# A change to a kernel

A Trainium2 kernel in raw Bass. Each change is traced through the code before it is run; then its result is given, and at the end why.

## The inputs

From the reference program:

~~~python
D_MODEL = 1024
BATCH = 1
SEQ = 1024
DEPTH = 1
CHUNK = 64
D_MIX = D_MODEL
GLA_W = D_MIX // 2
GLA_HEADS = 4
GLA_DV = GLA_W // GLA_HEADS
GLA_DK = GLA_DV // 2
GLA_QK_W = GLA_HEADS * GLA_DK
GLA_GATE_RANK = 16
GLA_GATE_TAU = 16.0
HGRN_W = D_MIX // 4
HGRN_HEADS = 4
HGRN_DV = HGRN_W // HGRN_HEADS
HGRN_DK = 64
HGRN_QK_W = HGRN_HEADS * HGRN_DK
SB_W = D_MIX - GLA_W - HGRN_W
SB_HEADS = 4
SB_DH = SB_W // SB_HEADS
SB_BLOCK = 128
IN_WIDTHS = (GLA_QK_W, GLA_QK_W, GLA_W, GLA_GATE_RANK, GLA_W,
             HGRN_QK_W, HGRN_QK_W, HGRN_W, HGRN_W,
             SB_W, SB_W, SB_W, SB_W)
D_IN = sum(IN_WIDTHS)
EPS = 1e-6
ROPE_THETA = 500000.0
Q_BLOCK = 128
A_HEADS = 8
A_KV_HEADS = 2
A_HEAD_DIM = 64
A_ROT_DIM = A_HEAD_DIM // 4
IDX_HEADS = 8
IDX_DIM = 64
IDX_ROT_DIM = IDX_DIM // 4
INDEX_TOPK_MAX = 256
B_HEADS = 8
B_Q_RANK = 256
B_KV_RANK = 128
B_NOPE_DIM = 64
B_ROPE_DIM = 32
B_V_DIM = 64
D_FF = 2816
CONV_WIDTH = 3
A_Q_W = A_HEADS * A_HEAD_DIM
def setup_inputs(seed=0):
    out = dict(first_inputs(seed))
    for name, value in second_inputs(seed + 1).items():
        if name != "x":
            out[name + "_2"] = value
    return out
def setup_inputs(seed=0):
    import zlib
    import numpy as np
    out = dict(_drawn_inputs(seed))
    spreads = {}
    factors = {'b_ada': 2.772,
     'b_gla_gate': 5.941,
     'gla_norm_w': 2.953,
     'hgrn_norm_w': 3.839,
     'norm_mix_g_2': 6.475,
     'idx_k_norm_g_2': 8.0,
     'q_a_norm_g_2': 8.0,
     'kv_a_norm_g_2': 8.0,
     'norm_ffn_g_2': 3.757,
     'conv_b_2': 7.852,
     'norm_final_g_2': 2.847}
    for name, (base, spread) in spreads.items():
        noise = np.random.default_rng([zlib.crc32(name.encode()), seed]).standard_normal(out[name].shape)
        drawn = base * np.exp(spread * noise) if base else spread * noise
        out[name] = __import__('jax').numpy.asarray(drawn.astype(out[name].dtype))
    for name, factor in factors.items():
        out[name] = (out[name] * factor).astype(out[name].dtype)
    return out
~~~

## The kernel

This version passes the check below. Parts that the changes do not touch are left out, as marked.

~~~python
import math
import numpy as np
import concourse.bass as bass
from concourse import mybir
F32 = mybir.dt.float32
F32R = mybir.dt.float32r
U32 = mybir.dt.uint32
I32 = mybir.dt.int32
ALU = mybir.AluOpType
ACT = mybir.ActivationFunctionType
AX = mybir.AxisListType
P = 128
T = 1024
NT = T // P
D = 1024
KB = D // P
W512 = 512
# ... lines 18 to 32 left out
class Steps:
    def __init__(self, k, name):
        self.sem, self.n = k.sem(name), 0
    def mark(self, ins):
        ins.then_inc(self.sem, 1)
        self.n += 1
        return self.n
class Weights:
    RING = 2
    def __init__(self, nc, place):
        self.slot = [place(f"weights_{i}", [P, KB * W512], 8 + 16 * i) for i in range(self.RING)]
        self.landed = [nc.alloc_semaphore(name=f"weights_landed_{i}") for i in range(self.RING)]
        self.freed = {}
        self.chunks = []
        self.issued = 0
        self.count = [0] * self.RING
        self.need = []
# ... lines 50 to 52 left out
    def view(self, n):
        _, blocks, width = self.chunks[n]
        return self.slot[n % self.RING][:, 0:blocks * width].rearrange("p (k n) -> p k n", n=width)
# ... lines 56 to 59 left out
        for at, src, width in self.chunks[n][0]:
# ... lines 61 to 67 left out
    def wait(self, pe, n):
        pe.wait_ge(self.landed[n % self.RING], self.need[n])
class Kernel:
    def __init__(self, nc):
        self.nc, self.own, self.cleared = nc, [], []
    def sem(self, name):
        self.own.append(self.nc.alloc_semaphore(name=name))
        return self.own[-1]
    def kept_sem(self, name):
        return self.nc.alloc_semaphore(name=name)
    def end_stage(self):
        for sem in self.cleared:
            self.nc.release_semaphore(sem)
        for sem in self.own:
            self.nc.gpsimd.sem_clear(sem)
        self.own, self.cleared = [], self.own
def plan(nc, k):
    def place(name, shape, kb, dt=F32):
        return nc.alloc_sbuf_tensor_at(name, shape, dt, offset=SBUF_BASE + int(kb * 1024))
    k.place = place
# ... lines 88 to 95 left out
    k.hT = place("hT", [P, KB, T], 40)
    k.keep = place("keep", [P, T], 208)
    k.oT = place("mixed_outT", [P, KB, T], 72)
    k.banks = nc.alloc_psum_tensor("banks", [P, 8, W512], F32)
    w = k.w
    cols = lambda a, lo, hi: a[:, lo:hi]
# ... lines 102 to 109 left out
    k.c_out = [w.add([(0, cols(k.w_out[0], h * 512, h * 512 + 512), 512)], KB, 512) for h in range(2)]
    k.c_aq = w.add([(0, cols(w_in2, AQ, AK), 512)], KB, 512)
    k.c_akv = w.add([(0, cols(w_in2, AK, IQ), 256)], KB, 256)
    k.c_iq = w.add([(0, cols(w_in2, IQ, IK), 512)], KB, 512)
    k.c_mix = w.add([(0, cols(w_in2, IK, GTA), GTA - IK)], KB, GTA - IK)
# ... lines 115 to 117 left out
    k.c_out2 = [w.add([(0, cols(k.w_out_2[0], h * 512, h * 512 + 512), 512)], KB, 512) for h in range(2)]
# ... lines 119 to 124 left out
class NormTranspose:
    def __init__(self, nc, k, name, x, scratch, out=None):
        self.nc, self.k, self.x, self.scratch, self.bank0 = nc, k, x, scratch, 0
        self.out = x if out is None else out
        self.squares = k.small[:, 0:8]
        self.rms = k.small[:, 8:16]
        self.rstd = k.small[:, 16:24]
        self.root = k.small[:, 24:32]
        s = lambda n: k.sem(f"{name}_{n}")
        self.summed, self.mean, self.rooted, self.inverted = s("summed"), s("mean"), s("rooted"), s("inverted")
        self.divided, self.turned, self.by_act, self.by_dve = s("divided"), s("turned"), s("stored_act"), s("stored_dve")
# ... lines 136 to 142 stand in the diff
    def dve_stats(self, dve):
        dve.wait_ge(self.summed, NT)
# ... lines 145 to 163 left out
    def store(self, eng, g):
        for i in range(NT):
            j = 2 * i + g
            eng.wait_ge(self.turned, j + 1)
            src = self.k.banks[:, self.bank0 + j % 4, :].rearrange("p (b t) -> p b t", t=P)
            dst = self.k.hT[:, 4 * g:4 * g + 4, i * P:(i + 1) * P]
            if g:
# ... lines 171 to 189 stand in the diff
    with nc.Block() as block:
        @block.sync
        def _(sp):
            for h in range(2):
                sp.dma_start(x[:, 4 * h:4 * h + 4, :], xd[4 * h:4 * h + 4].rearrange("i p d -> p i d")).then_inc(x_in[h], 16)
# ... lines 195 to 209 stand in the diff
            pool.affine_select(out=k.strict[:, :], in_=k.strict[:, :], compare_op=ALU.is_gt, fill=0.0, base=0,
                               pattern=[[-1, P]], channel_multiplier=1).then_inc(built, 1)
            for l in range(7):
# ... lines 213 to 218 left out
                pool.affine_select(out=v, in_=v, compare_op=ALU.is_ge, fill=0.0, base=0,
                                   pattern=[[-2 * h, nb], [0, h]], channel_multiplier=1).then_inc(pool_step.sem, 1)
                n += 1
                pool.wait_ge(pool_step.sem, n)
                pool.affine_select(out=v, in_=v, compare_op=ALU.is_ge, fill=0.0, base=h - 1,
                                   pattern=[[2 * h, nb], [0, h]], channel_multiplier=-1).then_inc(built, 1)
        @block.scalar
# ... lines 226 to 235 stand in the diff
            act.wait_ge(norm.by_act, NT)
            for b in range(0, KB, 2):
                nc.scalar.activation(k.hT[:, b, :], k.hT[:, b, :], ACT.Identity, bias=k.shiftcol[:, b:b + 1],
                                     scale=k.scalecol[:, b:b + 1]).then_inc(hmod, 1)
        @block.tensor
# ... lines 241 to 268 stand in the diff
            nc.vector.scalar_tensor_tensor(out=k.scalecol[:, :], in0=k.banks[:, 4, 8:16], scalar=1.0, in1=bcol[:, 8:16],
                                           op0=ALU.add, op1=ALU.add).then_inc(cols_done, 1)
            dve.wait_ge(cols_done, 2)
            dve.wait_ge(norm.by_act, NT)
            dve.wait_ge(norm.by_dve, NT)
# ... lines 274 to 285 stand in the diff
        self.nth = []
        count = {"act": 0, "dve": 0}
        for job in jobs:
            count[job["by"]] += 1
            self.nth.append(count[job["by"]])
            k.w.freed[job["chunk"]] = (self.done, len(self.nth))
        self.count = count
    def bank(self, j):
        return self.k.banks[:, j % self.nb, :]
    def pe_jobs(self, pe, lo, hi):
        k, w = self.k, self.k.w
# ... lines 297 to 310 stand in the diff
                else:
                    c, h = job["col"], job["half"]
                    ins = self.nc.tensor.matmul(self.bank(j), wv[:, b, c:c + P], src[:, b, h * 512:(h + 1) * 512],
                                                start=(b == 0), stop=(b == KB - 1))
            ins.then_inc(self.done, 1)
def feature_jobs(chunk, col, dest, how="copy", by=None):
    return [dict(chunk=chunk, kind="features", col=col, half=h, dest=dest, how=how,
                 by=by or ("act" if h == 0 else "dve")) for h in range(2)]
# ... lines 319 to 324 stand in the diff
    if how == "silu":
        return nc.scalar.activation(out, src, ACT.Silu)
    if how == "sigmoid":
        return nc.scalar.activation(out, src, ACT.Sigmoid)
    return nc.scalar.activation(out, src, ACT.Copy, scale=float(how))
# ... lines 330 to 337 left out
def run_stores(nc, proj, eng, who):
    for j, job in enumerate(proj.jobs):
        if job["by"] != who:
            continue
        width = job["width"] if job["kind"] == "tokens" else 512
        eng.wait_ge(proj.done, j + 1)
        store = store_act if who == "act" else store_dve
        store(nc, job_out(job), proj.bank(j)[:, 0:width], job["how"]).then_inc(proj.stored[who], 1)
class Mixer:
    def __init__(self, k, name, dv):
        p = k.place
        self.name, self.dv = name, dv
        self.qT = p(f"{name}_qT", [P, 2, T], 104)
        self.kT = p(f"{name}_kT", [P, 2, T], 112)
        self.bT = p(f"{name}_bT", [P, 2, T], 120)
        self.v = p(f"{name}_v", [P, NT, 4 * dv], 128)
        self.g = p(f"{name}_g", [P, NT, 4 * dv], 144)
        self.t0 = p(f"{name}_t0", [P, 2, T], 160)
        self.t1 = p(f"{name}_t1", [P, 2, T], 168)
        self.t2 = p(f"{name}_t2", [P, 2, T], 176)
        self.keep = k.keep
        self.gain = p(f"{name}_gain", [P, dv], 6)
# ... lines 360 to 370 left out
def stage_gla_projection(nc, k):
# ... lines 372 to 377 left out
    jobs = []
# ... lines 379 to 384 left out
    proj = Projection(nc, k, "gla_proj", jobs, banks=6)
# ... lines 386 to 391 stand in the diff
            k.w.load_up_to(sp, k.c_qfb + 1)
        @block.gpsimd
        def _(pool):
            n = Steps(k, "pool_step2")
            c = n.mark(pool.memset(m.keep[:, :], 1.0))
            pool.wait_ge(n.sem, c)
            pool.memset(m.keep[:, :].rearrange("p (i t) -> p i t", t=P)[:, :, 0:1], 0.0).then_inc(d.sem, 1)
        d.n += 1
        @block.scalar
        def _(act):
            act.dma_start(lra_w[:, :, :], k.w_in[0][:, LRA:GA].rearrange("(k p) n -> p k n", p=P)).then_inc(vec_in, 16)
            act.dma_start(gate2[:, :], k.w_gla_gate2[0]).then_inc(vec_in, 16)
# ... lines 404 to 411 left out
        def _(pe):
# ... lines 413 to 420 left out
            for g in range(2):
                if g:
                    proj.pe_jobs(pe, 8, 16)
                    pe.wait_ge(z_st, 2)
                for h in range(2):
# ... lines 426 to 431 stand in the diff
                for h in range(2):
# ... lines 433 to 435 left out
            dve.wait_ge(vec_in, 64)
            run_stores_range(nc, proj, dve, "dve", 0, 8)
# ... lines 438 to 443 stand in the diff
                                                      op0=ALU.max, op1=ALU.add))
            dve.wait_ge(d.sem, n)
# ... lines 446 to 451 stand in the diff
        if job["by"] != who:
            continue
        width = job["width"] if job["kind"] == "tokens" else 512
        eng.wait_ge(proj.done, j + 1)
        store = store_act if who == "act" else store_dve
        store(nc, job_out(job), proj.bank(j)[:, 0:width], job["how"]).then_inc(proj.stored[who], 1)
def stage_hgrn_projection(nc, k):
    m = k.hgrn = Mixer(k, "hgrn", 64)
    lg, ex, tot, pr, lb, om = (k.small[:, c:c + 2] for c in (66, 68, 70, 72, 74, 76))
    jobs = []
# ... lines 462 to 467 left out
    proj = Projection(nc, k, "hgrn_proj", jobs)
    vec_in = k.sem("hgrn_vec_in")
# ... lines 470 to 524 left out
def stage_gated_attention(nc, k, m, first_block):
# ... lines 526 to 530 left out
    O = p(f"{nm}_out", [P, NT, 2 * dv], 184)
# ... lines 532 to 548 left out
    o_mm, o_st, turned, t_st = sname("o_product"), sname("o_stored"), sname("o_turned"), sname("oT_stored")
    squares, gained, rec0 = sname("squares"), sname("gate_gained"), sname("state_head0")
    dn, an, an_o = Steps(k, f"{nm}_dve_norm"), Steps(k, f"{nm}_act_norm"), Steps(k, f"{nm}_act_out")
    bank = lambda b: k.banks[:, b, :]
# ... lines 553 to 818 left out
    jobs = []
# ... lines 820 to 826 left out
    proj = Projection(nc, k, "stick_proj", jobs)
# ... lines 828 to 846 left out
def stage_stick_attention(nc, k):
    p = k.place
    A = p("sb_rest", [P, 2, T], 136)
# ... lines 850 to 853 left out
    ones = p("ones", [P, P], 220)
# ... lines 855 to 863 left out
    x_in = k.kept_sem("x_again")
# ... lines 865 to 871 left out
    with nc.Block() as block:
# ... lines 873 to 939 left out
        def _(dve):
# ... lines 941 to 962 left out
            def store(n):
                i, h = items[n]
                dve.wait_ge(pv, n + 1)
                rows = slice(64 * (h % 2), 64 * (h % 2) + 64)
                tok = slice(i * P, (i + 1) * P)
                nc.vector.tensor_tensor(k.oT[rows, 6 + h // 2, tok], k.banks[rows, 6 + n % 2, 0:P],
                                        k.sb_gT[rows, h // 2, tok], ALU.mult).then_inc(o_done, 1)
# ... lines 970 to 977 left out
def stage_first_output(nc, k):
# ... lines 979 to 982 left out
    mixg = k.small[:, 160:168]
# ... lines 984 to 994 stand in the diff
        @block.sync
        def _(sp):
            sp.wait_ge(x1_done, NT)
            sp.dma_start(k.x1_dram.rearrange("(i p) d -> p i d", p=P), x[:, :, :]).then_inc(x1_out, 16)
            k.w.load_up_to(sp, k.c_akv)
# ... lines 1000 to 1005 stand in the diff
                pool.wait_ge(proj.stored["dve"], j + 1)
# ... lines 1007 to 1009 left out
# ... lines 1010 to 1015 stand in the diff
            act.wait_ge(d.sem, 1)
            a.mark(nc.scalar.activation(rt1, ms1, ACT.Sqrt))
# ... lines 1018 to 1023 stand in the diff
            pe.wait_ge(proj.stored["dve"], len(jobs))
# ... lines 1025 to 1031 stand in the diff
                h = job["dest"]
                nc.vector.tensor_tensor(tmp[:, j % 2, :], proj.bank(j), k.gate_row[:, h * 512:(h + 1) * 512],
# ... lines 1034 to 1045 left out
            norm.dve_divide(dve)
            norm.store(dve, 1)
# ... lines 1048 to 1054 stand in the diff
    d.mark(V.tensor_tensor(t[1], x2, sin, ALU.mult))
# ... lines 1056 to 1060 left out
def stage_second_projection(nc, k):
# ... lines 1062 to 1083 left out
    jobs = token_jobs(k.c_aq, 0, 512, lambda i: aq[:, i, :], 64 ** -0.5)
# ... lines 1085 to 1091 stand in the diff
    d = Steps(k, "second_dve")
    pl = Steps(k, "second_pool")
# ... lines 1094 to 1099 left out
    with nc.Block() as block:
# ... lines 1101 to 1103 left out
        @block.gpsimd
# ... lines 1105 to 1110 stand in the diff
            pool.wait_ge(ready, 2)
# ... lines 1112 to 1115 left out
        def _(act):
            slow = dict(allow_slow_non_contiguous=True)
            act.dma_start(posi, k.positions_2[0].rearrange("(i p) -> p i", p=P), **slow).then_inc(vec_in, 16)
# ... lines 1119 to 1131 stand in the diff
                nc.scalar.activation(k.aqT[:, :, tok], k.banks[:, 4 * (i % 2), :].rearrange("p (b t) -> p b t", t=P),
                                     ACT.Copy).then_inc(by_act, 1)
# ... lines 1134 to 1139 left out
        def _(pe):
# ... lines 1141 to 1146 left out
            for i in range(NT):
# ... lines 1148 to 1165 left out
                ins.then_inc(turned, 1)
# ... lines 1167 to 1172 stand in the diff
            dve.wait_ge(d.sem, d.n)
# ... lines 1174 to 1182 left out
            src = angv
            for c in (C1, C2, C3):
                dve.wait_ge(d.sem, d.n)
                d.mark(V.scalar_tensor_tensor(out=r, in0=turns, scalar=-c, in1=src, op0=ALU.mult, op1=ALU.add))
                src = r
            dve.wait_ge(d.sem, d.n)
            d.mark(V.tensor_scalar(r, r, 3.1415925, -3.1415925, ALU.min, ALU.max))
            dve.wait_ge(d.sem, d.n)
# ... lines 1191 to 1197 stand in the diff
            at = [0, 64, 320]
            for n, (c, w) in enumerate(cols):
# ... lines 1200 to 1232 left out
            dve.wait_ge(ready, 2)
            V.memset(sm[:, 79:80], 0.0).then_inc(ready, 1)
# ... lines 1235 to 1240 stand in the diff
                V.tensor_copy(k.iqT[:, :, tok], k.banks[:, 4 * (i % 2) + 1, :].rearrange("p (b t) -> p b t", t=P)).then_inc(by_dve, 1)
                dve.wait_ge(turned, 4 * i + 4)
# ... lines 1243 to 1320 left out
    jobs = []
    for c in range(16):
        jobs += feature_jobs(k.c_gate[c // 4], (c % 4) * P, None, "sigmoid", "act")
    proj = Projection(nc, k, "gates", jobs)
# ... lines 1325 to 1430 left out
    spread = p(f"{name}_inverse_spread", [P, 2, 512], at + 20)
# ... lines 1432 to 1437 left out
    mm, logit, prob, turned = s("scores"), s("logits"), s("probs"), s("probs_turned")
# ... lines 1439 to 1552 left out
    act_p, pe_p, dve_p, _ = attention(
        nc, k, "sparse",
        lambda h, i: k.aqT[:, h // 2, i * P:(i + 1) * P],
        lambda h, c: k.ak_pad[:, 2 * (h // 4) + h % 2, c * 512:(c + 1) * 512],
        lambda h, j: k.akv[:, j, 128 + (h // 4) * 64:128 + (h // 4) * 64 + 64],
        lambda dve, i: k.isc[:, i, :], 1.0, k.oaT, 96, (40, 48))
# ... lines 1559 to 1571 left out
    w_in, mm, st_a, st_d, kr, ready, turned, q_a, q_d = (s(n) for n in ("w_in", "product", "act", "dve", "rope_keys", "ready", "turned", "q_act", "q_dve"))
    d = Steps(k, "lat_rotate")
    jobs = [("q", i, c) for i in range(NT) for c in range(2)] + [("v", i, 0) for i in range(NT)] + \
# ... lines 1575 to 1682 left out
def stage_merge(nc, k):
    p = k.place
    mT = p("merged_T", [P, KB, T], 100)
    gates = p("gates_in", [P, 4, T], 132)
    pa, pb = p("part_a", [P, 2, 512], 148), p("part_b", [P, 2, 512], 152)
    k.h2 = p("h2", [P, NT, D], 160)
    k.h_hi = p("h_hi", [P, KB, T], 160, F32R)
    k.h_lo = p("h_lo", [P, KB, T], 40, F32R)
# ... lines 1691 to 1693 left out
    x1_in, vec_in, mm_a, mm_b, st_a, st_b, merged, gained, res = (s(n) for n in ("x1_in", "vec_in", "a", "b", "a_st", "b_st", "sum", "gained", "residual"))
    h2_out, rounded = s("h2_out"), s("h_rounded")
    k.w.freed[k.c_ba] = (mm_a, 16)
# ... lines 1697 to 1704 stand in the diff
        def _(sp):
# ... lines 1706 to 1719 left out
        def _(pool):
            for n in range(16):
                pool.wait_ge(st_a, n + 1)
                pool.wait_ge(st_b, n + 1)
                pool.tensor_tensor(mT[:, n // 2, (n % 2) * 512:(n % 2 + 1) * 512], pa[:, n % 2, :], pb[:, n % 2, :],
                                   ALU.add).then_inc(merged, 1)
# ... lines 1726 to 1731 stand in the diff
            act.wait_ge(h2_out, 16 * NT)
# ... lines 1733 to 1738 left out
        def _(pe):
            for n in range(16):
                f, c = n // 2, n % 2
                for br, (chunk, src, mm, st) in enumerate(((k.c_ba, k.oaT, mm_a, st_a), (k.c_bb, k.obT, mm_b, st_b))):
# ... lines 1743 to 1747 left out
                    for b in range(4):
# ... lines 1749 to 1760 stand in the diff
                    dve.wait_ge(g_in[f % 2], 32 * (f // 2 + 1))
                for br, (buf, mm, st) in enumerate(((pa, mm_a, st_a), (pb, mm_b, st_b))):
                    dve.wait_ge(mm, n + 1)
                    if n >= 2:
# ... lines 1765 to 1770 stand in the diff
                dve.wait_ge(proj.done, j + 1)
# ... lines 1772 to 1779 left out
            for b in range(KB):
# ... lines 1781 to 1790 stand in the diff
    Y = p("ffn_conv", [P, 4, T], 192)
# ... lines 1792 to 1795 left out
    vec_in = k.sem("conv_in")
    s = lambda n: k.sem("ffn_" + n)
    mm, y0, y1, y2, gate, out, hi_done, lo_done = (s(n) for n in ("u", "tap2", "tap1", "tap0", "silu", "act", "hi", "lo"))
    N = 2 * FBLK
    for n, c in enumerate(k.c_up):
        k.w.freed[c] = (lo_done, 4 * n + 4)
# ... lines 1802 to 1887 left out
    a_hi, a_lo = p("act_hi", [P, 2, T], 196, F32R), p("act_lo", [P, 2, T], 204, F32R)
    w_hi, w_lo = p("down_hi", [P, 2, 512], 212, F32R), p("down_lo", [P, 2, 512], 216, F32R)
    s = lambda n: k.sem("down_" + n)
    vec_in, h2_in, used, done, added, summed = (s(n) for n in ("vec_in", "h2_in", "used", "product", "added", "summed"))
# ... lines 1892 to 1982 left out
    k.b_ada = views["b_ada"]
# ... lines 1984 to 2066 left out
~~~

## The check

Each version is built for the chip and then run in the instruction-level simulator with its race detector on. The run must end, and the outputs must be finite and agree with the reference within bounds. A version can fail by a data race, a semaphore race, a deadlock, NaN or inf, wrong values, a read of memory that it has not written, or a refusal by the build. The simulator fills memory that was never written with NaN and refuses most reads of bytes that still belong to an earlier tile. The race detector takes semaphore waits and drains, with what follows from them, as order. Queue order serves between TensorE's matmuls and transposes, except in the row-tile case below; on another engine it does not order a compute instruction's write after an earlier compute instruction's read, whatever the distance. It also counts as data races, when nothing orders them, two engines on one PSUM bank and 32-partition quadrant, reads included; two matmuls from different row tiles of one tiling mode into one bank and quadrant; and two Pool instructions in which different Q7 cores both read or both write the same 16 partitions, the cores being counted from each operand's start partition. A wait on an engine's compute instruction covers its earlier compute instructions. Most reads of SBUF or PSUM bytes last written under another tensor's name are refused, padding included.

## Change 1, to the kernel above

~~~diff
--- before.py
+++ after.py
@@ -136,7 +136,10 @@
     def act_stats(self, act, ready):
         for i in range(NT):
             ready(act, i)
-            self.nc.scalar.activation(self.scratch[:, i, :], self.x[:, i, :], ACT.Square,
+            slots = self.scratch.shape[1]
+            if i >= slots:
+                act.wait_ge(self.summed, i - slots + 1)
+            self.nc.scalar.activation(self.scratch[:, i % slots, :], self.x[:, i, :], ACT.Square,
                                       accum_out=self.squares[:, i:i + 1]).then_inc(self.summed, 1)
         act.wait_ge(self.mean, 1)
         self.nc.scalar.activation(self.root, self.rms, ACT.Sqrt).then_inc(self.rooted, 1)
@@ -171,19 +174,33 @@
                 self.nc.vector.tensor_copy(dst, src).then_inc(self.by_dve, 1)
             else:
                 self.nc.scalar.activation(dst, src, ACT.Copy).then_inc(self.by_act, 1)
+def weigh_rows(eng, ready, w, cact, total, step):
+    eng.wait_ge(*ready)
+    for b in range(KB):
+        if b == 0:
+            n = step.mark(eng.tensor_scalar(total, w[:, b, :], cact[:, 0:1], None, ALU.mult))
+        else:
+            n = step.mark(eng.scalar_tensor_tensor(out=total, in0=w[:, b, :], scalar=cact[:, b:b + 1], in1=total,
+                                                   op0=ALU.mult, op1=ALU.add))
+        eng.wait_ge(step.sem, n)
 def stage_input(nc, k):
     x = k.place("x_tiles", [P, NT, D], 72)
-    ada = k.place("ada_weights", [P, 6, KB, 512], 104)
-    gate_bias = k.place("gate_bias", [P, D], 216)
+    ada = k.place("ada_weights", [P, 4, KB, 512], 104)
+    total = k.place("ada_totals", [P, 4, 512], 168)
+    k.ada_gate = k.place("ada_gate_weights", [P, 2, KB, 512], 72)
+    k.gate_bias = k.place("gate_bias", [P, D], 216)
     k.gate_row = k.place("gate_row", [P, D], 212)
-    crow = k.place("c_broadcast", [P, KB, P], 204)
+    k.ones = k.place("ones_square", [P, P], 7)
+    k.ada_gate_in = [k.kept_sem(f"ada_gate_in_{i}") for i in range(2)]
     ccol, cact, bcol = k.small[:, 32:40], k.small[:, 40:48], k.small[:, 48:64]
+    k.cact = cact
     norm = NormTranspose(nc, k, "norm1", x, k.hT)
     s = lambda n: k.sem(n)
     x_in = [s(f"x_in_{i}") for i in range(2)]
-    vec_in, ada_in = s("c_in"), [s(f"ada_in_{i}") for i in range(6)]
-    built, silu_done, spread = s("constants_built"), s("c_silu"), s("c_spread")
-    ada_mm, gate_mm, cols_done, hmod = s("ada_cols"), s("ada_gate"), s("mod_cols_done"), s("h_modulated")
+    vec_in, ada_in = s("c_in"), [s(f"ada_in_{i}") for i in range(4)]
+    built, silu_done = s("constants_built"), s("c_silu")
+    ada_mm, cols_done, hmod = s("ada_cols"), s("mod_cols_done"), s("h_modulated")
+    weighed = Steps(k, "rows_weighed")
     pool_step = Steps(k, "pool_step1")
     xd = k.x[0].rearrange("(i p) d -> i p d", p=P)
     wd = k.w_ada[0]
@@ -195,15 +212,18 @@
             for n in range(4):
                 sp.dma_start(ada[:, n, :, :], wd[:, n * 512:(n + 1) * 512].rearrange("(k p) n -> p k n", p=P)).then_inc(ada_in[n], 16)
             k.w.load_up_to(sp, 0)
-            for n in range(4, 6):
-                sp.dma_start(ada[:, n, :, :], wd[:, n * 512:(n + 1) * 512].rearrange("(k p) n -> p k n", p=P)).then_inc(ada_in[n], 16)
+            sp.wait_ge(norm.turned, 2 * NT)
+            for n in range(2):
+                sp.dma_start(k.ada_gate[:, n, :, :],
+                             wd[:, (n + 4) * 512:(n + 5) * 512].rearrange("(k p) n -> p k n", p=P)).then_inc(k.ada_gate_in[n], 16)
             k.w.load_up_to(sp, 1)
         @block.gpsimd
         def _(pool):
+            pool.memset(k.ones[:, :], 1.0).then_inc(pool_step.sem, 1)
             pool.memset(k.ident[:, :], 0.0).then_inc(pool_step.sem, 1)
             pool.memset(k.strict[:, :], 1.0).then_inc(pool_step.sem, 1)
             pool.memset(k.levels[:, :, :], 0.0).then_inc(pool_step.sem, 1)
-            n = 3
+            n = 4
             pool.wait_ge(pool_step.sem, n)
             pool.affine_select(out=k.ident[:, :], in_=k.ident[:, :], compare_op=ALU.not_equal, fill=1.0, base=0,
                                pattern=[[-1, P]], channel_multiplier=1).then_inc(built, 1)
@@ -226,10 +246,10 @@
         def _(act):
             act.dma_start(ccol, k.c.rearrange("o (k p) -> p (o k)", p=P), allow_slow_non_contiguous=True).then_inc(vec_in, 16)
             act.dma_start(bcol, k.b_ada[0, 0:2 * D].rearrange("(k p) -> p k", p=P), allow_slow_non_contiguous=True).then_inc(vec_in, 16)
-            act.dma_start(gate_bias[:, :], k.b_ada[0, 2 * D:3 * D].partition_broadcast(P)).then_inc(vec_in, 16)
-            norm.act_stats(act, lambda e, i: e.wait_ge(x_in[i // 4], 16))
+            act.dma_start(k.gate_bias[:, :], k.b_ada[0, 2 * D:3 * D].partition_broadcast(P)).then_inc(vec_in, 16)
             act.wait_ge(vec_in, 48)
             nc.scalar.activation(cact, ccol, ACT.Silu).then_inc(silu_done, 1)
+            norm.act_stats(act, lambda e, i: e.wait_ge(x_in[i // 4], 16))
             norm.store(act, 0)
             act.wait_ge(cols_done, 2)
             act.wait_ge(norm.by_dve, NT)
@@ -241,28 +261,21 @@
         def _(pe):
             pe.wait_ge(built, 1)
             norm.pe_transpose(pe)
-            pe.wait_ge(silu_done, 1)
             for n in range(4):
-                pe.wait_ge(ada_in[n], 16)
+                pe.wait_ge(weighed.sem, KB * (n + 1))
                 for j in range(4):
-                    for b in range(KB):
-                        ins = nc.tensor.matmul(k.banks[:, 4, 4 * n + j:4 * n + j + 1], ada[:, n, b, j * P:(j + 1) * P],
-                                               cact[:, b:b + 1], start=(b == 0), stop=(b == KB - 1))
+                    ins = nc.tensor.matmul(k.banks[:, 4, 4 * n + j:4 * n + j + 1], total[:, n, j * P:(j + 1) * P],
+                                           k.ones[:, 0:1], start=True, stop=True)
                 ins.then_inc(ada_mm, 1)
-            pe.wait_ge(spread, 1)
-            for n in range(4, 6):
-                pe.wait_ge(ada_in[n], 16)
-                for b in range(KB):
-                    ins = nc.tensor.matmul(k.banks[:, n + 1, :], crow[:, b, :], ada[:, n, b, :],
-                                           start=(b == 0), stop=(b == KB - 1))
-                ins.then_inc(gate_mm, 1)
         @block.vector
         def _(dve):
             norm.dve_stats(dve)
             norm.dve_divide(dve)
             dve.wait_ge(silu_done, 1)
-            nc.vector.tensor_copy(crow[:, :, :], cact.unsqueeze(2).to_broadcast([P, KB, P])).then_inc(spread, 1)
+            weigh_rows(nc.vector, (ada_in[0], 16), ada[:, 0], cact, total[:, 0, :], weighed)
             norm.store(dve, 1)
+            for n in range(1, 4):
+                weigh_rows(nc.vector, (ada_in[n], 16), ada[:, n], cact, total[:, n, :], weighed)
             dve.wait_ge(vec_in, 48)
             dve.wait_ge(ada_mm, 4)
             nc.vector.tensor_tensor(k.shiftcol[:, :], k.banks[:, 4, 0:8], bcol[:, 0:8], ALU.add).then_inc(cols_done, 1)
@@ -274,12 +287,9 @@
             for b in range(1, KB, 2):
                 nc.vector.tensor_scalar(k.hT[:, b, :], k.hT[:, b, :], k.scalecol[:, b:b + 1], k.shiftcol[:, b:b + 1],
                                         ALU.mult, ALU.add).then_inc(hmod, 1)
-            for h in range(2):
-                dve.wait_ge(gate_mm, h + 1)
-                nc.vector.tensor_tensor(k.gate_row[:, h * 512:(h + 1) * 512], k.banks[:, 5 + h, :],
-                                        gate_bias[:, h * 512:(h + 1) * 512], ALU.add).then_inc(hmod, 1)
 class Projection:
-    def __init__(self, nc, k, name, jobs, banks=8, src=None):
+    def __init__(self, nc, k, name, jobs, banks=8, src=None, parts=None):
+        self.parts = parts
         self.nc, self.k, self.jobs, self.nb, self.src = nc, k, jobs, banks, src
         self.done = k.sem(f"{name}_product")
         self.stored = {e: k.sem(f"{name}_stored_{e}") for e in ("act", "dve")}
@@ -297,14 +307,17 @@
         src = self.src if self.src is not None else k.hT
         for j in range(lo, hi):
             job = self.jobs[j]
-            if j == 0 or self.jobs[j - 1]["chunk"] != job["chunk"]:
+            if self.parts is None and (j == 0 or self.jobs[j - 1]["chunk"] != job["chunk"]):
                 w.wait(pe, job["chunk"])
             if j >= self.nb:
                 o = j - self.nb
                 pe.wait_ge(self.stored[self.jobs[o]["by"]], self.nth[o])
             wv = w.view(job["chunk"])
             for b in range(KB):
-                if job["kind"] == "tokens":
+                if self.parts is not None:
+                    i, width = job["tile"], job["width"]
+                    ins = self.parts.product(pe, self.bank(j)[:, 0:width], job["chunk"], i, b, width)
+                elif job["kind"] == "tokens":
                     i, c0, width = job["tile"], job["col"], job["width"]
                     ins = self.nc.tensor.matmul(self.bank(j)[:, 0:width], src[:, b, i * P:(i + 1) * P],
                                                 wv[:, b, c0:c0 + width], start=(b == 0), stop=(b == KB - 1))
@@ -319,6 +332,45 @@
 def token_jobs(chunk, col, width, dest, how="copy", by=None):
     return [dict(chunk=chunk, kind="tokens", tile=i, col=col, width=width, dest=dest, how=how,
                  by=by or ("act" if i % 2 == 0 else "dve")) for i in range(NT)]
+def products_of_parts(nc, out, a_hi, a_lo, b_hi, b_lo, start, stop):
+    nc.tensor.matmul(out, a_hi, b_hi, start=start, stop=False)
+    nc.tensor.matmul(out, a_hi, b_lo, start=False, stop=False)
+    return nc.tensor.matmul(out, a_lo, b_hi, start=False, stop=stop)
+class Parts:
+    def __init__(self, nc, k, name, chunks, h_hi, h_lo, kb, ready=None):
+        self.ready = ready
+        self.tiles = 0
+        self.nc, self.k, self.chunks, self.h_hi, self.h_lo = nc, k, chunks, h_hi, h_lo
+        self.hi = [k.place(f"{name}_hi_{i}", [P, KB * W512], at, F32R) for i, at in enumerate(kb)]
+        self.lo = [k.place(f"{name}_lo_{n % 2}", [P, KB * W512], 8 + 16 * (n % 2), F32R) for n in chunks[:2]]
+        self.hi_done, self.lo_done = k.sem(f"{name}_hi_done"), k.sem(f"{name}_lo_done")
+        self.waited = 0
+    def view(self, buf, n):
+        _, blocks, width = self.k.w.chunks[n]
+        return buf[self.chunks.index(n) % 2][:, 0:blocks * width].rearrange("p (k n) -> p k n", n=width)
+    def split_act(self, act, n):
+        if self.chunks.index(n) >= 2:
+            act.wait_ge(*self.k.w.freed[n - 2])
+        self.k.w.wait(act, n)
+        for b in range(KB):
+            self.nc.scalar.activation(self.view(self.hi, n)[:, b, :], self.k.w.view(n)[:, b, :], ACT.Copy).then_inc(self.hi_done, 1)
+    def split_dve(self, dve, n):
+        self.k.w.wait(dve, n)
+        for b in range(KB):
+            dve.wait_ge(self.hi_done, KB * self.chunks.index(n) + b + 1)
+            self.nc.vector.tensor_tensor(self.view(self.lo, n)[:, b, :], self.k.w.view(n)[:, b, :],
+                                         self.view(self.hi, n)[:, b, :], ALU.subtract).then_inc(self.lo_done, 1)
+    def product(self, pe, out, n, i, b, width):
+        need = KB * self.chunks.index(n) + b + 1
+        if self.waited < need:
+            pe.wait_ge(self.lo_done, need)
+            self.waited = need
+        if self.ready is not None and self.tiles <= i:
+            self.tiles = i + 1
+            pe.wait_ge(self.ready, i + 1)
+        tok = slice(i * P, (i + 1) * P)
+        return products_of_parts(self.nc, out, self.h_hi[:, b, tok], self.h_lo[:, b, tok],
+                                 self.view(self.hi, n)[:, b, 0:width], self.view(self.lo, n)[:, b, 0:width], b == 0, b == KB - 1)
 def store_act(nc, out, src, how):
     if how == "copy":
         return nc.scalar.activation(out, src, ACT.Copy)
@@ -386,6 +438,8 @@
     s = lambda n: k.sem(n)
     vec_in, lra_mm, lra_st, z_mm, z_st = s("gla_vec_in"), s("lra_mm"), s("lra_stored"), s("gate_z"), s("gate_z_stored")
     a, d = Steps(k, "gla_gate_act"), Steps(k, "gla_gate_dve")
+    weighed, gate_mm = Steps(k, "gate_rows_weighed"), k.sem("ada_gate")
+    totals = p("ada_gate_totals", [P, 2, 512], 192)
     with nc.Block() as block:
         @block.sync
         def _(sp):
@@ -426,6 +480,10 @@
                     nc.tensor.matmul(k.banks[:, 6 + h, :], gate2[:, g * P:(g + 1) * P], lraT[:, h * 512:(h + 1) * 512],
                                      start=True, stop=True).then_inc(z_mm, 1)
             proj.pe_jobs(pe, 16, 24)
+            pe.wait_ge(z_st, 4)
+            pe.wait_ge(weighed.sem, 2 * KB)
+            for h in range(2):
+                nc.tensor.matmul(k.banks[:, 6 + h, :], k.ones[:, :], totals[:, h, :], start=True, stop=True).then_inc(gate_mm, 1)
         @block.vector
         def _(dve):
             def negated(g):
@@ -438,6 +496,8 @@
             negated(0)
             run_stores_range(nc, proj, dve, "dve", 8, 16)
             negated(1)
+            for h in range(2):
+                weigh_rows(nc.vector, (k.ada_gate_in[h], 16), k.ada_gate[:, h], k.cact, totals[:, h, :], weighed)
             dve.wait_ge(a.sem, 3)
             dve.wait_ge(z_st, 4)
             n = d.mark(nc.vector.scalar_tensor_tensor(out=m.t1[:, :, :], in0=m.t0[:, :, :], scalar=0.0, in1=m.t1[:, :, :],
@@ -446,6 +506,10 @@
             n = d.mark(nc.vector.tensor_scalar(m.t1[:, :, :], m.t1[:, :, :], -1.0 / GLA_TAU, None, ALU.mult))
             dve.wait_ge(d.sem, n)
             summed_decay_dve(nc, dve, m, d)
+            for h in range(2):
+                dve.wait_ge(gate_mm, h + 1)
+                cols = slice(h * 512, (h + 1) * 512)
+                d.mark(nc.vector.tensor_tensor(k.gate_row[:, cols], k.banks[:, 6 + h, :], k.gate_bias[:, cols], ALU.add))
 def run_stores_range(nc, proj, eng, who, lo, hi):
     for j in range(lo, hi):
         job = proj.jobs[j]
@@ -984,11 +1048,16 @@
     sq1, ms1, rt1, rs1 = (k.small[:, c:c + 8] for c in (168, 176, 184, 192))
     jobs = [dict(chunk=k.c_out[h], kind="tokens", tile=i, col=0, width=512, by="dve", dest=h, how="gate")
             for i in range(NT) for h in range(2)]
-    proj = Projection(nc, k, "first_out", jobs, banks=6, src=k.oT)
+    o_hi, o_lo = p("mixed_hi", [P, KB, T], 112, F32R), p("mixed_lo", [P, KB, T], 72, F32R)
+    o_rounded, o_split = k.sem("mixed_rounded"), k.sem("mixed_split")
+    parts = Parts(nc, k, "first_out", k.c_out, o_hi, o_lo, (144, 192), o_split)
+    proj = Projection(nc, k, "first_out", jobs, banks=6, parts=parts)
     norm = NormTranspose(nc, k, "norm2", x, k.hT, p("x1_normed", [P, NT, D], 112))
     s = lambda n: k.sem(n)
     vec_in, added, summed, gained, x1_done = s("fnw_in"), s("residual_added"), s("x1_summed"), s("hT_gained"), s("x1_done")
-    x1_out = k.sem("x1_out")
+    x1_out, rounded = k.sem("x1_out"), k.sem("n_rounded")
+    k.n_hi = p("normed_hi", [P, KB, T], 128, F32R)
+    k.n_lo = p("normed_lo", [P, KB, T], 40, F32R)
     d = Steps(k, "first_out_dve")
     a = Steps(k, "first_out_act")
     with nc.Block() as block:
@@ -1000,6 +1069,9 @@
             sp.wait_ge(x1_out, 16)
         @block.gpsimd
         def _(pool):
+            for i in range(NT):
+                tok = slice(i * P, (i + 1) * P)
+                pool.tensor_copy(o_hi[:, :, tok], k.oT[:, :, tok]).then_inc(o_rounded, 1)
             pool.wait_ge(k.x_again, 16)
             for j, job in enumerate(jobs):
                 i, h = job["tile"], job["dest"]
@@ -1010,6 +1082,8 @@
         def _(act):
             act.dma_start(fnw[:, :], k.final_norm_w.partition_broadcast(P)).then_inc(vec_in, 16)
             act.dma_start(mixg, k.norm_mix_g_2[0].rearrange("(k p) -> p k", p=P), allow_slow_non_contiguous=True).then_inc(vec_in, 16)
+            for h in range(2):
+                parts.split_act(act, k.c_out[h])
             for i in range(NT):
                 act.wait_ge(added, 2 * i + 2)
                 nc.scalar.activation(k.hT[:, i, :], x[:, i, :], ACT.Square, accum_out=sq1[:, i:i + 1]).then_inc(summed, 1)
@@ -1018,6 +1092,10 @@
             act.wait_ge(summed, NT)
             norm.act_stats(act, lambda e, i: e.wait_ge(x1_done, i + 1))
             norm.store(act, 0)
+            act.wait_ge(norm.by_act, NT)
+            act.wait_ge(norm.by_dve, NT)
+            for b in range(KB):
+                nc.scalar.activation(k.n_hi[:, b, :], k.hT[:, b, :], ACT.Copy, scale=mixg[:, b:b + 1]).then_inc(rounded, 1)
         @block.tensor
         def _(pe):
             proj.pe_jobs(pe, 0, len(jobs))
@@ -1025,7 +1103,17 @@
             norm.pe_transpose(pe)
         @block.vector
         def _(dve):
+            def rest_of_mixed(i):
+                tok = slice(i * P, (i + 1) * P)
+                dve.wait_ge(o_rounded, i + 1)
+                nc.vector.tensor_tensor(o_lo[:, :, tok], k.oT[:, :, tok], o_hi[:, :, tok], ALU.subtract).then_inc(o_split, 1)
+            rest_of_mixed(0)
+            for h in range(2):
+                parts.split_dve(dve, k.c_out[h])
+            rest_of_mixed(1)
             for j, job in enumerate(jobs):
+                if j % 2 == 0 and j // 2 + 2 < NT:
+                    rest_of_mixed(j // 2 + 2)
                 dve.wait_ge(proj.done, j + 1)
                 if j >= 2:
                     dve.wait_ge(added, j - 1)
@@ -1048,7 +1136,9 @@
             dve.wait_ge(norm.by_act, NT)
             dve.wait_ge(norm.by_dve, NT)
             for b in range(KB):
-                nc.vector.tensor_scalar(k.hT[:, b, :], k.hT[:, b, :], mixg[:, b:b + 1], None, ALU.mult).then_inc(gained, 1)
+                dve.wait_ge(rounded, b + 1)
+                nc.vector.scalar_tensor_tensor(out=k.n_lo[:, b, :], in0=k.hT[:, b, :], scalar=mixg[:, b:b + 1],
+                                               in1=k.n_hi[:, b, :], op0=ALU.mult, op1=ALU.subtract).then_inc(gained, 1)
 def rope_dve(nc, dve, d, x1, x2, cos, sin, t):
     V = nc.vector
     d.mark(V.tensor_tensor(t[0], x1, cos, ALU.mult))
@@ -1085,7 +1175,9 @@
     jobs += token_jobs(k.c_akv, 0, 256, lambda i: k.akv[:, i, :])
     jobs += token_jobs(k.c_iq, 0, 512, lambda i: iq[:, i, :], 64 ** -0.5)
     jobs += token_jobs(k.c_mix, 0, GTA - IK, lambda i: mix[:, i, :])
-    proj = Projection(nc, k, "second_proj", jobs)
+    parts = Parts(nc, k, "second", [k.c_aq, k.c_akv, k.c_iq, k.c_mix], k.n_hi, k.n_lo, (161, 177))
+    proj = Projection(nc, k, "second_proj", jobs, parts=parts)
+    restored = k.sem("hT_restored")
     s = lambda n: k.sem(n)
     vec_in, table, rooted, copies, turned = s("second_vec_in"), s("angles"), s("mix_rooted"), s("twice"), s("heads_turned")
     by_act, by_dve, ready = s("heads_act"), s("heads_dve"), s("heads_ready")
@@ -1105,6 +1197,9 @@
         def _(pool):
             for f, v in enumerate(freq):
                 pool.memset(inv[:, f:f + 1], v).then_inc(pl.sem, 1)
+            pool.wait_ge(proj.done, len(jobs))
+            for b in range(KB):
+                pool.tensor_tensor(k.hT[:, b, :], k.n_hi[:, b, :], k.n_lo[:, b, :], ALU.add).then_inc(restored, 1)
             pool.wait_ge(ready, 1)
             pool.tensor_copy(ik2[:, :, :].rearrange("p i (two f) -> p i two f", two=2),
                              mix[:, :, 0:64].unsqueeze(2).to_broadcast([P, NT, 2, 64])).then_inc(copies, 1)
@@ -1119,13 +1214,19 @@
             act.dma_start(ikg[:, :], k.idx_k_norm_g_2[0].partition_broadcast(P)).then_inc(vec_in, 16)
             act.dma_start(qg, k.q_a_norm_g_2[0].rearrange("(k p) -> p k", p=P), **slow).then_inc(vec_in, 16)
             act.dma_start(kvg, k.kv_a_norm_g_2[0].rearrange("(k p) -> p k", p=P), **slow).then_inc(vec_in, 16)
+            parts.split_act(act, k.c_aq)
+            parts.split_act(act, k.c_akv)
             run_stores_range(nc, proj, act, "act", 0, 8)
             act.wait_ge(table, 1)
             nc.scalar.activation(k.sin[:, :, :], r, ACT.Sin).then_inc(rooted, 1)
             nc.scalar.activation(k.cos[:, :, :], ab, ACT.Sin).then_inc(rooted, 1)
-            run_stores_range(nc, proj, act, "act", 8, len(jobs))
+            parts.split_act(act, k.c_iq)
+            run_stores_range(nc, proj, act, "act", 8, 16)
+            parts.split_act(act, k.c_mix)
+            run_stores_range(nc, proj, act, "act", 16, len(jobs))
             act.wait_ge(table, 2)
             nc.scalar.activation(rt[:, :, :], ms[:, :, :], ACT.Sqrt).then_inc(rooted, 1)
+            act.wait_ge(restored, KB)
             for i in range(NT):
                 tok = slice(i * P, (i + 1) * P)
                 act.wait_ge(turned, 4 * i + 1)
@@ -1167,6 +1268,8 @@
         @block.vector
         def _(dve):
             V = nc.vector
+            parts.split_dve(dve, k.c_aq)
+            parts.split_dve(dve, k.c_akv)
             run_stores_range(nc, proj, dve, "dve", 0, 8)
             dve.wait_ge(vec_in, 64)
             d.mark(V.tensor_copy(k.posq[:, :], posi))
@@ -1191,7 +1294,10 @@
             d.mark(V.scalar_tensor_tensor(out=ab, in0=r, scalar=-1.0, in1=r, op0=ALU.mult, op1=ALU.min))
             dve.wait_ge(d.sem, d.n)
             V.tensor_scalar(ab, ab, math.pi / 2, None, ALU.add).then_inc(table, 1)
-            run_stores_range(nc, proj, dve, "dve", 8, len(jobs))
+            parts.split_dve(dve, k.c_iq)
+            run_stores_range(nc, proj, dve, "dve", 8, 16)
+            parts.split_dve(dve, k.c_mix)
+            run_stores_range(nc, proj, dve, "dve", 16, len(jobs))
             for e in ("act", "dve"):
                 dve.wait_ge(proj.stored[e], proj.count[e])
             cols = [(c_ik, 64), (c_cq, 256), (c_ckv, P)]
@@ -1235,6 +1341,7 @@
             rope(heads(aq[:, :, :], 64), 8, 8, 0)
             dve.wait_ge(ready, 3)
             V.memset(sm[:, 79:80], 0.0).then_inc(ready, 1)
+            dve.wait_ge(restored, KB)
             for i in range(NT):
                 tok = slice(i * P, (i + 1) * P)
                 dve.wait_ge(turned, 4 * i + 2)
@@ -1697,8 +1804,11 @@
     k.w.freed[k.c_bb] = (mm_b, 16)
     jobs = [dict(chunk=k.c_out2[h], kind="tokens", tile=i, col=0, width=512, by="dve", dest=h, how="add")
             for i in range(NT) for h in range(2)]
-    proj = Projection(nc, k, "second_out", jobs, banks=8, src=mT)
-    norm = NormTranspose(nc, k, "norm3", k.h2, k.hT, p("h2_normed", [P, NT, D], 100))
+    m_hi, m_lo = p("merged_hi", [P, KB, T], 40, F32R), p("merged_lo", [P, KB, T], 100, F32R)
+    m_rounded, m_split = s("rounded"), s("split")
+    parts = Parts(nc, k, "second_out", k.c_out2, m_hi, m_lo, (72, 193))
+    proj = Projection(nc, k, "second_out", jobs, banks=8, parts=parts)
+    norm = NormTranspose(nc, k, "norm3", k.h2, p("square_scratch", [P, 4, D], 132), p("h2_normed", [P, NT, D], 100))
     ga = lambda n: k.gate_dram[n]
     with nc.Block() as block:
         @block.sync
@@ -1726,6 +1836,14 @@
         @block.scalar
         def _(act):
             act.dma_start(ffng, k.norm_ffn_g_2[0].rearrange("(k p) -> p k", p=P), allow_slow_non_contiguous=True).then_inc(vec_in, 16)
+            for n in range(16):
+                act.wait_ge(merged, n + 1)
+                nc.scalar.activation(m_hi[:, n // 2, (n % 2) * 512:(n % 2 + 1) * 512],
+                                     mT[:, n // 2, (n % 2) * 512:(n % 2 + 1) * 512], ACT.Copy).then_inc(m_rounded, 1)
+            act.wait_ge(mm_a, 16)
+            act.wait_ge(mm_b, 16)
+            for h in range(2):
+                parts.split_act(act, k.c_out2[h])
             norm.act_stats(act, lambda e, i: e.wait_ge(proj.stored["dve"], 2 * i + 2))
             norm.store(act, 0)
             act.wait_ge(vec_in, 16)
@@ -1749,12 +1867,17 @@
                         ins = nc.tensor.matmul(k.banks[:, 2 * (n % 4) + br, :], wv[:, b, f * P:(f + 1) * P],
                                                src[:, b, c * 512:(c + 1) * 512], start=(b == 0), stop=(b == 3))
                     ins.then_inc(mm, 1)
-            pe.wait_ge(merged, 16)
+            pe.wait_ge(m_split, 16)
             proj.pe_jobs(pe, 0, len(jobs))
             pe.wait_ge(proj.stored["dve"], len(jobs))
             norm.pe_transpose(pe)
         @block.vector
         def _(dve):
+            def rest_of_merged(n):
+                cols = slice((n % 2) * 512, (n % 2 + 1) * 512)
+                dve.wait_ge(m_rounded, n + 1)
+                nc.vector.tensor_tensor(m_lo[:, n // 2, cols], mT[:, n // 2, cols], m_hi[:, n // 2, cols],
+                                        ALU.subtract).then_inc(m_split, 1)
             for n in range(16):
                 f, c = n // 2, n % 2
                 if c == 0:
@@ -1765,6 +1888,11 @@
                         dve.wait_ge(merged, n - 1)
                     nc.vector.tensor_tensor(buf[:, n % 2, :], k.banks[:, 2 * (n % 4) + br, :],
                                             gates[:, 2 * (f % 2) + br, c * 512:(c + 1) * 512], ALU.mult).then_inc(st, 1)
+                if n:
+                    rest_of_merged(n - 1)
+            rest_of_merged(15)
+            for h in range(2):
+                parts.split_dve(dve, k.c_out2[h])
             dve.wait_ge(x1_in, 16)
             for j, job in enumerate(jobs):
                 i, h = job["tile"], job["dest"]
@@ -1781,10 +1909,6 @@
                 dve.wait_ge(rounded, b + 1)
                 nc.vector.scalar_tensor_tensor(out=k.h_lo[:, b, :], in0=k.hT[:, b, :], scalar=ffng[:, b:b + 1],
                                                in1=k.h_hi[:, b, :], op0=ALU.mult, op1=ALU.subtract).then_inc(gained, 1)
-def products_of_parts(nc, out, a_hi, a_lo, b_hi, b_lo, start, stop):
-    nc.tensor.matmul(out, a_hi, b_hi, start=start, stop=False)
-    nc.tensor.matmul(out, a_hi, b_lo, start=False, stop=False)
-    return nc.tensor.matmul(out, a_lo, b_hi, start=False, stop=stop)
 def stage_ffn_up(nc, k):
     p = k.place
     k.act = p("ffn_act", [P, FBLK, T], 72)
~~~

### Trace

1. Inventory in diff order.
 - `act_stats`: scratch index `i % slots`, self-wait on `summed`.
 - `weigh_rows`, `stage_input`: `ada` cut to 4 chunks, `total` at 168, `ada_gate` at 72 over `x`, `k.ones` at 7, kept semaphores, silu moved first.
 - `Projection` and `Parts`: hi/lo F32R operands, `lo` over the weight slots.
 - GLA projection: gate totals at 192, banks 6 and 7, `gate_row` moved here.
 - `stage_first_output`: `o_hi` 112, `o_lo` 72, hi buffers 144/192, `n_hi` 128, `n_lo` 40.
 - Second projection: hi buffers 161/177, `restored`.
 - `stage_merge`: `m_hi` 40, `m_lo` 100, hi buffers 72/193, scratch 132.
 - `products_of_parts` moves up.

2. `act_stats`. With `k.hT`, shape `[P, 8, T]`, slots is 8 and the wait never runs. With `square_scratch`, slots is 4: i=4 waits `summed >= 1`, and i=7 waits 4, which is the square of tile 3, the same slot. The write-after-write is ordered.

3. Input sizes. `x` is 8*1024*4 B = 32 KiB, 72 to 104. `ada` is 4*8*512*4 B = 64 KiB, 104 to 168. `total` is 8 KiB, to 176. `ada_gate` is 32 KiB, exactly over `x`. Can its DMA overtake a read of `x`? SP waits `norm.turned` at 2*NT = 16, the last transpose; squares and division precede those transposes. Closed.

4. `weigh_rows`. The first trip writes `total`, and each trip waits on its own mark before the in-place next one, as the Trainium skill's Vector page requires for a same-engine read-after-write. Counts are 8, 16, 24, 32, and PE waits `KB * (n + 1)`. The value is the sum over b of w times c per partition; a matmul against `k.ones[:, 0:1]` sums the partitions. `cact` is covered by `silu_done`. Each one-column product has `start=True`; clearing the bank's written-bits harms nothing because nothing accumulates.

5. `k.ones` is written by Pool, counted in `pool_step.sem` to 4; Pool waits 4 before the select that raises `built`, and PE waits `built`. It takes 7 to 7.5; the gain at 6 ends at 6.5 for dv=128. The placements in lines 88 to 95 are left out.

6. Could the input stage lock? ACT does silu after `vec_in` 48, its own three DMAs, then stats. DVE weighs chunk 0 before its stores, needing `silu_done` and `ada_in[0]`, whose DMA SP issues before its new wait. The transposes then drain through both stores. No cycle.

7. GLA. DVE weighs both gate halves after `negated(1)`; the DMAs were issued in the previous stage, and `ada_gate_in` is kept, so no clear reaches it. PE waits `z_st` 4 before rewriting banks 6 and 7, and `weighed` 16. Does the projection share those banks? `banks=6` uses 0 to 5. `gate_row` reads bank 6 after `gate_mm` 1 and bank 7 after 2, while `gate_bias` landed under `vec_in` 48. The stage's other small placements are left out.

8. `Parts` slots. Each hi buffer is 16 KiB. `lo` sits on the weight slot with the same blocks and width, so `split_dve` overwrites exactly what it reads. ACT's read of block b precedes it through `hi_done`. Chunks are added consecutively, so `index % 2` and `n % 2` select consistent slots. Reuse of hi waits `freed[n-2]`; a reload of the slot under `lo` waits the same `proj.done`.

9. First output, PE. Job 0 needs `lo_done` 1 to 8 and `o_split` 1; job 1 needs 9 to 16; job 2 needs `o_split` 2; job 14 needs 8. DVE issues `rest_of_mixed` 0, both splits, 1, then 2 at j=0 through 7 at j=10. Every tile is produced before DVE waits for its product. Pool makes all eight `o_hi` pieces before `x_again`.

10. `o_lo` over `oT`. Tile i of `oT` is read by Pool first (`o_rounded` i+1), then by DVE, which overwrites the same addresses; other tiles' bytes are disjoint. Only `o_lo` is read afterwards. Closed.

11. `n_hi`, 128 to 160, covers half of `x1_normed` and hi buffer 0. ACT waits `by_act` and `by_dve`, so all transposes and products are finished. Does ACT read `mixg` without waiting `vec_in`? No such wait is printed on ACT. In the old code DVE read `mixg` after `norm.store(dve, 1)` with only `by_act`/`by_dve` waits there, so its DMA wait stands earlier in DVE's left-out lines; ACT's `by_dve` wait inherits it. `n_lo` is in place of `hT`, each block after `rounded` b+1.

12. Second projection order. ACT splits 0 and 1, stores 0 to 7, waits `table`, splits `c_iq` after `proj.done` 8, stores 8 to 15, then splits `c_mix` after 16. DVE raises `table` before its `c_iq` split. PE job 16 needs `lo_done` 17 and job 8's store; both follow from PE reaching 16. No cycle.

13. `restored`. Pool waits `proj.done` 32, then writes `hT` over `n_lo` from `n_hi + n_lo`; later readers find bytes under `hT`. ACT and DVE wait `restored` 8 before their head stores. Pool's `inv` memsets precede that wait, so DVE's angle work is not held. Placements of `aq`, `iq`, `mix` and the tables are left out.

14. Merge. At n, DVE raises both `st`, then splits n-1, needing `merged` n, which Pool has from the previous trip. The final call handles 15. PE waits `m_split` 16, covering DVE's earlier bank reads. `m_lo` replaces `mT` only after ACT's rounding. ACT waits `mm_a` and `mm_b` 16 before filling the hi buffers. Scratch 132 to 148 reuses `gates`, whose reads precede `proj.stored`. `h2_normed` at 100 and `hT` at 40 are rewritten only after every product has ended. Where `oaT` and `obT` sit relative to `m_hi` at 40 is left out.

15. Arithmetic. Three products per block, start only at b=0's first and stop at the last; only low times low is dropped. Stationary operands are 128 columns, outputs at most 512. Pool touches no PSUM, and the narrow dtype F32R is 4 bytes.

16. No printed line yields a fault. The riskiest access is the in-place `lo` over the weight slots, closed by `hi_done` and by `freed` before each reload. The remaining risk lies in unprinted placements and in rounding. The forecast is a pass.

Verdict before the run: it passes the check (chance of passing: 73 in 100).

### Result

The version passed the check.

## Why change 1 passed

A near version was refused by the build:

~~~text
ValueError: I-131: Engine Pool is invalid for TensorScalarPtr instruction. Must be DVE. A scalar_tensor_tensor runs only on the Vector engine (DVE), and the compiler refuses the program. Use nc.vector.scalar_tensor_tensor
  line 2095, in build: stage_input(nc, k)
  line 217, in stage_input: @block.gpsimd
  line 244, in _: weigh_rows(pool, (ada_in[n], 16), ada[:, n], cact, total[:, n, :], by_pool)
  line 180, in weigh_rows: n = step.mark(eng.scalar_tensor_tensor(out=total, in0=w[:, b, :], scalar=cact[:, b:b + 1], in1=total,
~~~

From that version to this one (the hunks that bear on the fault; 12 others are left out):

~~~diff
--- before.py
+++ after.py
@@ -198,5 +201,5 @@
     built, silu_done = s("constants_built"), s("c_silu")
     ada_mm, cols_done, hmod = s("ada_cols"), s("mod_cols_done"), s("h_modulated")
-    by_pool, by_dve = Steps(k, "rows_weighed_pool"), Steps(k, "rows_weighed_dve")
+    weighed = Steps(k, "rows_weighed")
     pool_step = Steps(k, "pool_step1")
     xd = k.x[0].rearrange("(i p) d -> i p d", p=P)
@@ -240,7 +243,4 @@
                 pool.affine_select(out=v, in_=v, compare_op=ALU.is_ge, fill=0.0, base=h - 1,
                                    pattern=[[2 * h, nb], [0, h]], channel_multiplier=-1).then_inc(built, 1)
-            pool.wait_ge(silu_done, 1)
-            for n in range(2):
-                weigh_rows(pool, (ada_in[n], 16), ada[:, n], cact, total[:, n, :], by_pool)
         @block.scalar
         def _(act):
@@ -263,6 +263,5 @@
             norm.pe_transpose(pe)
             for n in range(4):
-                step, first = (by_pool, 0) if n < 2 else (by_dve, 2)
-                pe.wait_ge(step.sem, KB * (n - first + 1))
+                pe.wait_ge(weighed.sem, KB * (n + 1))
                 for j in range(4):
                     ins = nc.tensor.matmul(k.banks[:, 4, 4 * n + j:4 * n + j + 1], total[:, n, j * P:(j + 1) * P],
@@ -273,8 +272,9 @@
             norm.dve_stats(dve)
             norm.dve_divide(dve)
+            dve.wait_ge(silu_done, 1)
+            weigh_rows(nc.vector, (ada_in[0], 16), ada[:, 0], cact, total[:, 0, :], weighed)
             norm.store(dve, 1)
-            dve.wait_ge(silu_done, 1)
-            for n in range(2, 4):
-                weigh_rows(nc.vector, (ada_in[n], 16), ada[:, n], cact, total[:, n, :], by_dve)
+            for n in range(1, 4):
+                weigh_rows(nc.vector, (ada_in[n], 16), ada[:, n], cact, total[:, n, :], weighed)
             dve.wait_ge(vec_in, 48)
             dve.wait_ge(ada_mm, 4)
@@ -446,6 +451,4 @@
             pool.wait_ge(n.sem, c)
             pool.memset(m.keep[:, :].rearrange("p (i t) -> p i t", t=P)[:, :, 0:1], 0.0).then_inc(d.sem, 1)
-            for h in range(2):
-                weigh_rows(pool, (k.ada_gate_in[h], 16), k.ada_gate[:, h], k.cact, totals[:, h, :], weighed)
         d.n += 1
         @block.scalar
@@ -494,4 +497,6 @@
             run_stores_range(nc, proj, dve, "dve", 8, 16)
             negated(1)
+            for h in range(2):
+                weigh_rows(nc.vector, (k.ada_gate_in[h], 16), k.ada_gate[:, h], k.cact, totals[:, h, :], weighed)
             dve.wait_ge(a.sem, 3)
             dve.wait_ge(z_st, 4)
~~~

The new helper `weigh_rows(eng, ready, w, cact, total, step)` takes its engine as an argument and issues `eng.scalar_tensor_tensor(out=total, ...)` for every block after the first. Its engine argument therefore decides whether the build accepts that instruction. Every call in this version passes `nc.vector`: chunks 0 to 3 in the input stage and both gate halves in the GLA stage.

The near version called `weigh_rows(pool, (ada_in[n], 16), ...)` for `n in range(2)`, and again from the GLA Pool block. The build stopped in `stage_input` with "Engine Pool is invalid for TensorScalarPtr instruction. Must be DVE". The rule comes from the message: `scalar_tensor_tensor` runs only on DVE. The GLA call breaks the same rule, but the build stopped before it; not run.

Moving the work also moved its order. One `weighed` counter reaches 8, 16, 24 and 32, matching `pe.wait_ge(weighed.sem, KB * (n + 1))`. DVE waits `silu_done` before its first `weigh_rows`. Each trip waits on its own mark before reading `total` again; the Trainium skill's Vector page says that the DRAIN after each DVE op does not make a same-engine read-after-write safe, and here no other instruction stands between the trips.

On a chip. No chip run of this version is shown, and a pass in the simulator leaves that open.

The trace in hindsight. The forecast was right. For the weighed rows, steps 4, 6 and 7 settle counts, the in-place wait and the order on DVE. Step 4 never asks which engine may run `scalar_tensor_tensor`; step 15 checks Pool only for PSUM access. The rule that stopped the near version was thus satisfied but not examined.

Steps 5, 7, 13 and 14 left placements open, step 8 relied on the unprinted weight reload, and step 11 inferred the `mixg` wait from left-out DVE lines. The pass settles these for the checker only. Rounding, left open in step 16, stayed within bounds.

To carry over. When a helper takes its engine as a parameter, check each instruction it issues against every engine passed to it; `scalar_tensor_tensor` is refused on Pool, and moving it to DVE requires recounting the semaphore its consumer waits on.
